# A change to a kernel

A Trainium2 kernel in raw Bass. Each change is traced through the code before it is run; then its result is given, and at the end why.

## The inputs

From the reference program:

~~~python
D_MODEL = 1024
BATCH = 1
SEQ = 512
DEPTH = 2
HEAD_DIM = 64
Q_BLOCK = 128
ROPE_THETA = 10000.0
NORM_EPS = 1e-6
A_HEADS = 4
A_V_DIM = 2 * HEAD_DIM
B_HEADS = 8
B_PATTERNS = ((128, 1), (512, 4), (2048, 16))
C_HEADS = 4
C_NOPE_DIM = 64
C_ROPE_DIM = 32
C_V_DIM = 128
C_Q_RANK = 384
C_KV_RANK = 256
D_HEADS = 4
D_HEAD_DIM = 128
MIX_WIDTH = A_HEADS * A_V_DIM + B_HEADS * HEAD_DIM
EVEN_WIDTHS = (A_HEADS * 2 * HEAD_DIM, A_HEADS * 2 * HEAD_DIM, A_HEADS * A_V_DIM,
               B_HEADS * HEAD_DIM, B_HEADS * HEAD_DIM, B_HEADS * HEAD_DIM)
ODD_WIDTHS = (C_Q_RANK, C_KV_RANK, C_ROPE_DIM,
              D_HEADS * D_HEAD_DIM, D_HEADS * D_HEAD_DIM, D_HEADS * D_HEAD_DIM)
EVEN_IN = 3072
ODD_IN = 2208
D_FF = 2816
CONV_WIDTH = 3
N_EVEN = (DEPTH + 1) // 2
N_ODD = DEPTH // 2
kernel_name = "hybrid_diff_dilated_mla_stickbreak_trunk"
_drawn_inputs = setup_inputs
def setup_inputs(seed: int = 0) -> dict:
    key = jax.random.key(seed)
    ks = iter(jax.random.split(key, 32))
    def dense(shape, fan_in):
        return jax.random.normal(next(ks), shape, jnp.float32) * (fan_in ** -0.5)
    def gain(shape):
        return 1.0 + 0.02 * jax.random.normal(next(ks), shape, jnp.float32)
    def small(shape, std):
        return std * jax.random.normal(next(ks), shape, jnp.float32)
    return {
        "x": jax.random.normal(next(ks), (BATCH, SEQ, D_MODEL), jnp.float32),
        "mix_norm_g": gain((DEPTH, D_MODEL)),
        "ffn_norm_g": gain((DEPTH, D_MODEL)),
        "final_norm_g": gain((D_MODEL,)),
        "ab_w_in": dense((N_EVEN, D_MODEL, EVEN_IN), D_MODEL),
        "a_lambda_q1": small((N_EVEN, HEAD_DIM), 0.1),
        "a_lambda_k1": small((N_EVEN, HEAD_DIM), 0.1),
        "a_lambda_q2": small((N_EVEN, HEAD_DIM), 0.1),
        "a_lambda_k2": small((N_EVEN, HEAD_DIM), 0.1),
        "a_subln_g": gain((N_EVEN, A_V_DIM)),
        "ab_w_out": dense((N_EVEN, MIX_WIDTH, D_MODEL), MIX_WIDTH),
        "cd_w_in": dense((N_ODD, D_MODEL, ODD_IN), D_MODEL),
        "c_q_norm_g": gain((N_ODD, C_Q_RANK)),
        "c_w_uq": dense((N_ODD, C_Q_RANK, C_HEADS * (C_NOPE_DIM + C_ROPE_DIM)), C_Q_RANK),
        "c_kv_norm_g": gain((N_ODD, C_KV_RANK)),
        "c_w_ukv": dense((N_ODD, C_KV_RANK, C_HEADS * (C_NOPE_DIM + C_V_DIM)), C_KV_RANK),
        "cd_w_out": dense((N_ODD, MIX_WIDTH, D_MODEL), MIX_WIDTH),
        "ffn_w_up": dense((DEPTH, D_MODEL, 2 * D_FF), D_MODEL),
        "ffn_conv_w": dense((DEPTH, CONV_WIDTH, D_FF), CONV_WIDTH),
        "ffn_conv_b": small((DEPTH, D_FF), 0.01),
        "ffn_w_down": dense((DEPTH, D_FF, D_MODEL), D_FF),
    }
def setup_inputs(seed=0):
    import zlib
    import numpy as np
    out = dict(_drawn_inputs(seed))
    spreads = {}
    factors = {'ffn_norm_g': 2.963,
     'final_norm_g': 2.995,
     'a_lambda_q1': 8.0,
     'a_subln_g': 4.072,
     'c_q_norm_g': 8.0,
     'c_kv_norm_g': 8.0,
     'ffn_conv_b': 8.0}
    for name, (base, spread) in spreads.items():
        noise = np.random.default_rng([zlib.crc32(name.encode()), seed]).standard_normal(out[name].shape)
        drawn = base * np.exp(spread * noise) if base else spread * noise
        out[name] = __import__('jax').numpy.asarray(drawn.astype(out[name].dtype))
    for name, factor in factors.items():
        out[name] = (out[name] * factor).astype(out[name].dtype)
    return out
~~~

## The kernel

This version passes the check below. Parts that the changes do not touch are left out, as marked.

~~~python
import math
from contextlib import ExitStack
import concourse.bass as bass
from concourse import mybir
SEQ, DM, DFF = 512, 1024, 2816
NT = SEQ // 128
KT = DM // 128
FT = DFF // 128
UNIT = 2048
LO_COLS = 512
REGION = 17024
PAIRS = FT // 2
LAST = PAIRS - 1
# ... lines 14 to 33 left out
def trunk_program(nc, x_in, weights, consts, masks, vectors, gains, out):
    f32, f32r, bf16 = mybir.dt.float32, mybir.dt.float32r, mybir.dt.bfloat16
    ACT, ALU, AX = mybir.ActivationFunctionType, mybir.AluOpType, mybir.AxisListType
    ds = bass.ds
    n_tiles = W_ALL
    with ExitStack() as ctx:
        def sb(name, shape, dt=f32):
            return ctx.enter_context(nc.sbuf_tensor(name, shape, dt))
        def sem(name):
            return ctx.enter_context(nc.semaphore(name))
        x = sb("x", [128, NT, DM])
        hT_hi = sb("hT_hi", [128, KT, SEQ], f32r)
# ... lines 46 to 52 stand in the diff
        y = region[:, 0:12288].rearrange("p (t n) -> p t n", t=NT)
        act = region[:, 0:FT * SEQ].rearrange("p (j n) -> p j n", j=FT)
        final = region[:, 0:4096].rearrange("p (t n) -> p t n", t=NT)
        dk = region[:, 0:2048].rearrange("p (c n) -> p c n", c=4)
        c_tok = region[:, 4096:6784].rearrange("p (t n) -> p t n", t=NT)
        kr = c_tok[:, :, 640:672]
        o_C = region[:, 4096:6144].rearrange("p (t n) -> p t n", t=NT)
        dv = region[:, 6784:8832].rearrange("p (t n) -> p t n", t=NT)
# ... lines 61 to 73 left out
        qk = sb("qk", [128, 4, SEQ])
# ... lines 75 to 114 left out
        spare_at = nc.sbuf_base
        spare = sb("spare", [128, 1536])
        def at(name, shape, offset, dt=f32r):
            return nc.alloc_sbuf_tensor_at(name, shape, dt, offset=offset)
        xn_at, act_end = region_at + 4 * REGION, region_at + 4 * FT * SEQ
        T_PLACES = ((xn_at, xn_at + 4096), (xn_at + 8192, cst_at + 4 * C_CMUL), (act_end, act_end + 4096))
# ... lines 121 to 137 stand in the diff
        w_loaded = [sem("w_loaded0"), sem("w_loaded1")]
        w_hi_ready, w_lo_ready, mm_done = sem("w_hi_ready"), sem("w_lo_ready"), sem("mm_done")
        first_loaded, warm_ready = sem("first_loaded"), sem("warm_ready")
        first_high, first_low, scale_ready = sem("first_high"), sem("first_low"), sem("scale_ready")
        masks_ready, ones_ready, out_low = sem("masks_ready"), sem("ones_ready"), sem("out_low")
        first_out_high, first_out_low = sem("first_out_high"), sem("first_out_low")
        first_copied, whole_copied = sem("first_copied"), sem("whole_copied")
        lam_dots, lam_exps = sem("lam_dots"), sem("lam_exps")
        x_done = sem("x_done")
        ss_ready, var_ready, sd_ready = sem("ss_ready"), sem("var_ready"), sem("sd_ready")
        src_ready = sem("src_ready")
        turned, turn_hi, turn_lo = sem("turned"), sem("turn_hi"), sem("turn_lo")
        part_low, part_sum = sem("part_low"), sem("part_sum")
        head_high, head_low = sem("head_high"), sem("head_low")
        rope_ready, qk_turned, qT_ready, kT_ready = sem("rope_ready"), sem("qk_turned"), sem("qT_ready"), sem("kT_ready")
        scores_ready, max_ready, exp_ready, mult_ready = sem("scores_ready"), sem("max_ready"), sem("exp_ready"), sem("mult_ready")
        pT_ready, pT_copied, pv_ready, o_ready = sem("pT_ready"), sem("pT_copied"), sem("pv_ready"), sem("o_ready")
# ... lines 155 to 164 stand in the diff
        o_hi = sem("o_hi")
        half_turned, half_hi, half_lo, early_added = sem("half_turned"), sem("half_hi"), sem("half_lo"), sem("early_added")
        d_k, latent_sum, dv_copied, c_copied, c_squared, c_turned, c_hi, c_lo, q_scaled, kv_scaled, c_roped = (
            sem(n) for n in ("d_k", "latent_sum", "dv_copied", "c_copied", "c_squared", "c_turned", "c_hi", "c_lo",
                             "q_scaled", "kv_scaled", "c_roped"))
        d_q, d_scores, d_soft, d_sp, d_arg, d_exp, d_turned, d_copied, d_pv, d_out = (
            sem(n) for n in ("d_q", "d_scores", "d_soft", "d_sp", "d_arg", "d_exp", "d_turned", "d_copied", "d_pv", "d_out"))
        front_added, front_squared, front_scaled, rstd_ready = (
            sem(n) for n in ("front_added", "front_squared", "front_scaled", "rstd_ready"))
        act_own, dve_own, pool_own = sem("act_own"), sem("dve_own"), sem("pool_own")
        block = ctx.enter_context(nc.Block())
        class Own:
            def __init__(self, eng, steps):
                self.eng, self.steps, self.n, self.shift = eng, steps, 0, 0
            def mark(self, ins):
                ins.then_inc(self.steps, 1)
                self.n += 1
                return self.n
            def wait(self, value):
                self.eng.wait_ge(self.steps, self.shift + value)
            def link(self, ins):
                self.wait(self.mark(ins))
# ... lines 187 to 201 left out
        PLAIN_TURN, MLP_TURN = (0, 2, 4, 6), (0, 2, 4, 0)
# ... lines 203 to 227 left out
        def _(sp):
            def load(m, slot, used=UNIT):
                sp.dma_start(w_raw[:, slot, 0:used], weights[m, :, 0:used]).then_inc(w_loaded[slot], 16)
            sp.dma_start(cst[:, 0:C_CMUL], consts[:, 0:C_CMUL]).then_inc(ident_loaded, 16)
            sp.dma_start(w_raw[:, 0, 0:768], weights[0, :, 0:768]).then_inc(first_loaded, 16)
            sp.dma_start(w_raw[:, 0, 768:IN_COLS], weights[0, :, 768:IN_COLS]).then_inc(w_loaded[0], 16)
# ... lines 234 to 240 left out
            with sp.Fori(1, n_tiles // 2) as j:
                for slot in range(2):
                    sp.wait_ge(w_lo_ready, 2 * j + slot - 1)
                    sp.dma_start(w_raw[:, slot, :].unsqueeze(1),
                                 weights[ds(2 * j + slot, 1), :, :].rearrange("m p n -> p m n"))\
                      .then_inc(w_loaded[slot], 16)
# ... lines 247 to 259 left out
        def _(pool):
# ... lines 261 to 281 left out
            def rope_tile(g, t, first=False):
# ... lines 283 to 293 left out
                pool.tensor_tensor(q_dst, t1[:, 0:2, :], t2[:, 0:2, :], ALU.add).then_inc(rope_ready, 1)
                pool.tensor_tensor(k_dst, t1[:, 2:4, :], t2[:, 2:4, :], ALU.add).then_inc(rope_ready, 1)
# ... lines 296 to 311 left out
            for c in range(0, 1024, LO_COLS):
                cols = slice(c, c + LO_COLS)
                ins = pool.tensor_tensor(w_lo[:, W_OUT0 % 2, cols], w_raw[:, W_OUT0 % 2, cols],
                                         w_hi[:, W_OUT0 % 2, cols].bitcast(f32), ALU.subtract)
            ins.then_inc(first_out_low, 1)
            rope_group(7)
# ... lines 318 to 323 stand in the diff
                        pool.wait_ge(w_hi_ready, 2 * i + (n0 + half + 1))
                        for a in (0, 512):
                            low(w_lo[:, half, a:a + 512], w_raw[:, half, a:a + 512], w_hi[:, half, a:a + 512])
# ... lines 327 to 338 stand in the diff
            split_range(W_DN0, W_C + 2)
            split_lo(W_C + 2, (W_C + 2) % 2, 1440, 480)
            split_lo(W_UQ, W_UQ % 2, 1152, 384)
            split_lo(W_UKV, W_UKV % 2, 1536)
            pool.wait_ge(c_copied, 8)
            kr4 = kr.unsqueeze(2)
            t1 = c_tmp[:, 0, 0:128].rearrange("p (t d) -> p t d", t=NT).unsqueeze(2)
            t2 = c_tmp[:, 1, 0:128].rearrange("p (t d) -> p t d", t=NT).unsqueeze(2)
            c4, s4 = cos32.unsqueeze(2), sin32.unsqueeze(2)
# ... lines 348 to 352 left out
            pool.tensor_copy(k4[:, :, :, 64:96], kr4.broadcast_to([128, NT, 4, 32])).then_inc(c_roped, 1)
            for t in range(NT):
# ... lines 355 to 357 left out
                c4, s4 = (tab[:, t, :].unsqueeze(1).broadcast_to([128, 4, 32]) for tab in (cos32, sin32))
# ... lines 359 to 364 left out
            pool.tensor_tensor(w_lo[:, W_OUT1 % 2, 1536:UNIT], w_raw[:, W_OUT1 % 2, 1536:UNIT],
                               w_hi[:, W_OUT1 % 2, 1536:UNIT].bitcast(f32), ALU.subtract).then_inc(w_lo_ready, 1)
# ... lines 367 to 370 left out
        def _(sc):
            own = Own(sc, act_own)
            def split_hi(slot, fill, used=UNIT):
                sc.wait_ge(w_loaded[slot], 16 * fill)
                sc.activation(w_hi[:, slot, 0:used], w_raw[:, slot, 0:used], ACT.Copy).then_inc(w_hi_ready, 1)
            def split_piece(m, a, b, last):
                sc.wait_ge(w_loaded[m % 2], 16 * (m // 2 + 1))
# ... lines 378 to 385 left out
            def split_after_in_loop(i, n0):
                sc.wait_ge(mm_done, 8 * i + 4 * (n0 + 1))
# ... lines 388 to 414 left out
                              accum_out=ss[:, t:t + 1]).then_inc(ss_ready, 1)
            turns = [0]
            def turn_tile(t, banks=PLAIN_TURN):
                for g in range(2):
# ... lines 419 to 426 stand in the diff
                      .then_inc(raw_copied[l], 1)
            def turn():
                for t in range(NT):
                    turn_tile(t)
                turns[0] += 1
            def norm(k, n):
# ... lines 433 to 443 left out
                if before_mlp:
                    copy_raw(k // 2, 0, turns[0])
                square(k, 3)
                root(k, 3, eps[:, 0:1])
                sc.wait_ge(mm_done, 4 * n + B_FREE)
                split_hi((n + 1) % 2, (n + 1) // 2 + 2)
                turn_tile(2)
# ... lines 451 to 458 stand in the diff
                              ps[:, bank, :].rearrange("p (j n) -> p j n", j=4), ACT.Copy).then_inc(half_hi, 1)
            def late_half(l):
                n0, place = (W_OUT1, 0) if l else (W_OUT0, 4)
                for t in range(NT):
                    if t == 3:
                        sc.wait_ge(mm_done, 4 * (n0 + 2))
                        split_hi((n0 + 1) % 2, (n0 + 1) // 2 + 2)
                    half_high((5, 9)[l] + t, t, place, t)
            def head_highs(g, between=None):
                for m in range(2):
# ... lines 469 to 472 left out
                    sc.activation(q_split[rows, m, :], ps[rows, 2, :], ACT.Copy, scale=0.125).then_inc(head_high, 1)
                    sc.wait_ge(qk_turned, 2 * g + 2)
                    sc.activation(k_high[rows, m, :], ps[rows, 1, :], ACT.Copy).then_inc(head_high, 1)
                    sc.wait_ge(head_high, 6 * g + 3 * m + 2)
                    sc.activation(k_high[other, m, :], k_high[rows, m, :].bitcast(f32), ACT.Copy).then_inc(head_high, 1)
# ... lines 478 to 499 left out
            def copy_pair(g, i):
# ... lines 501 to 504 left out
                sc.activation(probsT[:, i % 2, 0:w], ps[:, MIX_BANK[i], 0:w], ACT.Copy).then_inc(pT_copied, 2)
# ... lines 506 to 526 left out
            def copy_turned(g, k):
# ... lines 528 to 531 left out
                sc.activation(probsT[:, m, 0:w], ps[:, 2 + m, 0:w], ACT.Copy).then_inc(pT_copied, 1)
# ... lines 533 to 581 left out
            def mlp(l, n0):
                n1 = n0 + FT
                def gate_start(i, s, source):
                    col = V_CONV + l * FT * 4 + 4 * s
                    sc.activation(qk[:, s, :], source, ACT.Identity, scale=vec[:, ds(8 * i + (col + 2), 1)],
                                  bias=vec[:, ds(8 * i + (col + 3), 1)]).then_inc(conv_started[l], 1)
                def silu(i):
                    for s in range(2):
                        sc.wait_ge(conv_done[l], 2 * i + s + 1)
                        sc.activation(qk[:, s, :], qk[:, s, :], ACT.Silu).then_inc(silu_ready[l], 1)
                def block_high(i, half):
# ... lines 593 to 624 stand in the diff
                        sc.preload_act_table_set("sqrt_and_others")
                        split_after(n1 - 1)
                        load_gain()
# ... lines 628 to 643 stand in the diff
                    sc.activation(hT_hi[:, 4 * slot + u0:4 * slot + u0 + count, :], act[:, ds(kt, count), :], ACT.Copy)\
                      .then_inc(act_hi[l], count)
                sc.wait_ge(mm_done, 4 * n1)
                halves(0, 4, 1)
                for j in range(4):
                    sc.wait_ge(mm_done, 4 * (n1 + j + 1))
                    split_hi(j % 2, (n1 + j) // 2 + 2)
# ... lines 651 to 655 left out
                with sc.Fori(0, 2) as i:
                    for b in range(2):
                        sc.wait_ge(mm_done, 8 * i + 4 * (n1 + b + 5))
                        split_hi(b, i + ((n1 + 4) // 2 + 2))
                        halves(0, 8 * i + (2 + 4 * b), b)
                sc.wait_ge(mm_done, 4 * (n1 + 9))
# ... lines 662 to 681 left out
            sc.wait_ge(w_loaded[0], 16)
            sc.activation(w_hi[:, 0, 768:IN_COLS], w_raw[:, 0, 768:IN_COLS], ACT.Copy).then_inc(w_hi_ready, 1)
# ... lines 684 to 723 left out
            def d_query(h):
                sc.wait_ge(mm_done, 4 * ((W_DQK, W_DQK + 1, W_D23, W_D23 + 1)[h]) + 2)
                sc.activation(qk[:, h, :], ps[:, (0, 2, 4, 4)[h], :], ACT.Copy, scale=128 ** -0.5).then_inc(d_q, 1)
# ... lines 727 to 743 left out
            def out_high(n):
                p, i, m, w = d_unit(n)
                sc.wait_ge(d_pv, n + 2)
                sc.activation(oT_hi[:, 2 * p:2 * p + 2, i * 128:(i + 1) * 128],
                              ps[:, 6 + n // 2 % 2, 0:256].rearrange("p (m q) -> p m q", m=2), ACT.Copy).then_inc(o_hi, 1)
# ... lines 749 to 835 left out
        def _(ve):
# ... lines 837 to 839 left out
            turns = [0]
# ... lines 841 to 853 left out
            def rsqrt(t):
                ve.wait_ge(sd_ready, roots[0])
                at = slice(t, t + 1)
# ... lines 857 to 882 left out
            def add_to_x(n, t):
                ve.wait_ge(mm_done, 4 * n + X_STEPS[t])
                part = x[:, t, 512:1024]
                ve.tensor_tensor(part, part, ps[:, 4 + t, :], ALU.add).then_inc(x_done, 1)
            def add_last_quarter(n):
                ve.wait_ge(x_done, norm_base(4) + NT)
                ve.wait_ge(mm_done, 4 * n + X_STEPS[NT - 1] + 1)
                part = x[:, NT - 1, 768:1024]
# ... lines 891 to 951 left out
            def half_low(count, bank, place, t):
                ve.wait_ge(half_hi, count)
                hi = hT_hi[:, place:place + 4, t * 128:(t + 1) * 128]
                ve.tensor_tensor(hT_lo[:, place:place + 4, t * 128:(t + 1) * 128],
                                 ps[:, bank, :].rearrange("p (j n) -> p j n", j=4), hi.bitcast(f32),
                                 ALU.subtract).then_inc(half_lo, 1)
            def add_early(n0, f, bank=None):
                c, t = f // 4, f % 4
                ve.wait_ge(mm_done, 4 * n0 + f + 1)
                xs = x[:, t, 512 * c:512 * c + 512]
                ve.tensor_tensor(xs, xs, ps[:, bank or 4 + f % 2, :], ALU.add).then_inc(early_added, 1)
# ... lines 963 to 990 left out
            def combine(g, i):
# ... lines 992 to 998 left out
                ve.scalar_tensor_tensor(mix[:, i % 2, 0:w], probs[:, 1, 0:w], ratio[:, i:i + 1], probs[:, 0, 0:w],
                                        ALU.mult, ALU.add).then_inc(mix_ready, 1)
            def mixed_out(g, i):
# ... lines 1002 to 1004 left out
                ve.scalar_tensor_tensor(o_tmp[:, :], o, 1.0, o, ALU.mult, ALU.mult,
                                        accum_out=ss[:, ds(g + 4 * i, 1)]).then_inc(o_ready, 1)
# ... lines 1007 to 1063 left out
            def attention_c(h, g):
                for s in range(2):
# ... lines 1066 to 1068 left out
                    ve.tensor_copy(qk[0:96, 2 + s, :], ps[0:96, 5 + 2 * s, :]).then_inc(kT_ready, 1)
# ... lines 1070 to 1076 left out
                    f = EARLY_FILL[g].get(k)
                    if f is not None:
                        add_early(W_OUT1, f)
            def late_first(n, t):
                ve.wait_ge(mm_done, 4 * n + (1, 2, 3, 6)[t])
# ... lines 1082 to 1088 stand in the diff
                        col = V_CONV + l * FT * 4 + 4 * s
                        ve.wait_ge(conv_started[l], 2 * i + s + 1)
                        own.link(ve.scalar_tensor_tensor(qk[:, s, 1:SEQ], sources[s][:, 0:SEQ - 1],
                                                         vec[:, ds(8 * i + (col + 1), 1)], qk[:, s, 1:SEQ],
                                                         ALU.mult, ALU.add))
# ... lines 1094 to 1131 stand in the diff
                        ve.wait_ge(act_hi[l], u + 2)
                        ve.tensor_tensor(hT_lo[:, u:u + 2, :], act[:, u:u + 2, :], hT_hi[:, u:u + 2, :].bitcast(f32),
# ... lines 1134 to 1170 stand in the diff
                    end()
                pair(LAST, last=True)
                def lows_of(done, u0, kt, slot, count=4):
                    ve.wait_ge(act_hi[l], done)
                    places = slice(4 * slot + u0, 4 * slot + u0 + count)
                    ve.tensor_tensor(hT_lo[:, places, :], act[:, ds(kt, count), :], hT_hi[:, places, :].bitcast(f32),
                                     ALU.subtract).then_inc(act_lo[l], count)
# ... lines 1178 to 1183 left out
                ve.wait_ge(mm_done, 4 * (n1 + 5) + 2)
                for t in range(NT):
                    part = x[:, t, 0:512]
# ... lines 1187 to 1207 left out
            def first_part_low(cols, made):
                ve.tensor_tensor(w_lo[:, 0, cols], w_raw[:, 0, cols], w_hi[:, 0, cols].bitcast(f32),
                                 ALU.subtract).then_inc(made, 1)
            ve.wait_ge(first_loaded, 16)
            ve.tensor_copy(w_hi[:, 0, 0:768], w_raw[:, 0, 0:768]).then_inc(first_high, 1)
# ... lines 1213 to 1220 left out
            ve.wait_ge(w_loaded[1], 16)
            ve.tensor_copy(w_hi[:, 1, 0:IN_COLS], w_raw[:, 1, 0:IN_COLS]).then_inc(w_hi_ready, 1)
# ... lines 1223 to 1237 left out
            ve.sem_inc(scale_ready, 1)
# ... lines 1239 to 1242 left out
            def rope(t):
# ... lines 1244 to 1250 left out
                ve.tensor_tensor(stage_q(t), t1[:, 0:2, :], t2[:, 0:2, :], ALU.add).then_inc(rope_ready, 1)
                ve.tensor_tensor(stage_k(t), t1[:, 2:4, :], t2[:, 2:4, :], ALU.add).then_inc(rope_ready, 1)
# ... lines 1253 to 1255 left out
            own.wait(2)
# ... lines 1257 to 1299 left out
            def copy_low_out(n):
                p, i, m, w = d_unit(n)
                ve.wait_ge(o_hi, n // 2 + 1)
                at = (slice(2 * p, 2 * p + 2), slice(i * 128, (i + 1) * 128))
# ... lines 1304 to 1346 left out
            for t in range(NT):
# ... lines 1348 to 1353 left out
                if t < 3:
                    ve.wait_ge(w_hi_ready, W_OUT1 + 1)
                    part = slice(512 * t, 512 * t + 512)
# ... lines 1357 to 1373 left out
            for t in range(NT):
# ... lines 1375 to 1384 left out
                at = slice(t, t + 1)
# ... lines 1386 to 1394 left out
        def _(pe):
# ... lines 1396 to 1398 left out
            turns = [0]
# ... lines 1400 to 1421 left out
            def last_two(n, a_part, b_part, b_ready=None, a_bank=4, a_ready=None):
                for step in ("A0", "A1", "A2", "B0", "B1", "A3", "x0", "B2", "x1", "B3"):
# ... lines 1424 to 1428 left out
                    k0, first = a_part if step[0] == "A" else b_part
# ... lines 1430 to 1555 left out
            def project_late(l):
                n0, place, last_group = (W_OUT1, 0, 9) if l else (W_OUT0, 4, 7)
# ... lines 1558 to 1581 left out
            def part(g, u):
                if u % 4 == 0:
                    pe.wait_ge(w_lo_ready, 2 * g + (u // 4 + 1))
                if u < 2:
                    pe.wait_ge(part_sum, 4 * (g - 1) + (u - 1))
                elif u < 6:
                    pe.wait_ge(part_low, 4 * (g - 1) + (u - 1))
                else:
                    pe.wait_ge(part_sum, 4 * (g - 1) + (u - 5))
                part_product(g, u, 4 + u % 2, (0, 1, 2), True, True)
# ... lines 1592 to 1736 left out
            def mlp(l, n0):
                n1 = n0 + FT
                def weights_of(half, name):
                    if name in ("A11", "A12", "A22", "S1"):
                        j = ("A11", "A12", "A22", "S1").index(name)
                        return tuple(w[:, half, 512 * j:512 * j + 512] for w in (w_hi, w_lo))
                    j = ("S2", "S3", "S4").index(name)
                    return tuple(w[half][:, 512 * j:512 * j + 512] for w in (s_hi, s_lo))
                def moving(name):
                    if name in ("T1", "T2", "T4"):
                        j = ("T1", "T2", "T4").index(name)
# ... lines 1748 to 1755 stand in the diff
                    for k in range(4):
                        for n, (w, t) in enumerate(((wh, th), (wh, tl), (wl, th))):
                            ins = pe.matmul(ps[:, 4 * half + bank, col:col + 256], w[:, 128 * k:128 * k + 128], t[:, k, :],
# ... lines 1759 to 1785 stand in the diff
                    block_tile(i, 0)
                    block_tile(i, 1)
                block_tile(LAST, 0)
                block_tile(LAST, 1, last=True)
                def down_tile(slot, parts, last, wait_w, wait_lo):
                    pe.wait_ge(w_lo_ready, wait_w)
                    pe.wait_ge(act_lo[l], wait_lo)
                    for c, units, first, stop, incs in parts:
                        for t in range(NT):
                            for u in units:
                                for n, (h, w) in enumerate(PASSES):
                                    ins = pe.matmul(ps[:, 4 * c + t, :], h[:, 4 * slot + u, t * 128:(t + 1) * 128],
                                                    w[:, slot, u * 512:(u + 1) * 512],
                                                    start=first and u == units[0] and n == 0,
                                                    stop=stop and u == units[-1] and n == 2)
# ... lines 1801 to 1809 stand in the diff
                                  2 * i + (n1 + b + 2), 8 * i + 4 * (b + 2))
                down_tile(1, [(0, (0, 1), False, True, (0, 0, 0, 2)), (1, (2, 3), True, False, (0, 0, 0, 2))],
                          False, n1 + 6, 24)
                for j in (6, 7, 8):
                    down_tile(j % 2, [(1, four, False, False, every)], False, n1 + j + 1, 4 * (j + 1))
                pe.wait_ge(act_lo[l], 40)
                last_two(n1 + 9, (4, False), (0, False), lambda: pe.wait_ge(act_lo[l], 44))
# ... lines 1817 to 1841 left out
            pe.wait_ge(first_low, 1)
# ... lines 1843 to 1900 left out
            def latent(what, parts):
# ... lines 1902 to 1904 left out
                for part in parts:
                    if t == 0:
                        pe.wait_ge(w_lo_ready, n + part + 1)
# ... lines 1908 to 1917 left out
                    ins.then_inc((mm_done, latent_sum)[part], 1)
# ... lines 1919 to 2118 left out
~~~

## The check

Each version is built for the chip and then run in the instruction-level simulator with its race detector on. The run must end, and the outputs must be finite and agree with the reference within bounds. A version can fail by a data race, a semaphore race, a deadlock, NaN or inf, wrong values, a read of memory that it has not written, or a refusal by the build. The simulator fills memory that was never written with NaN and refuses most reads of bytes that still belong to an earlier tile. The race detector takes semaphore waits and drains, with what follows from them, as order. Queue order serves between TensorE's matmuls and transposes, except in the row-tile case below; on another engine it does not order a compute instruction's write after an earlier compute instruction's read, whatever the distance. It also counts as data races, when nothing orders them, two engines on one PSUM bank and 32-partition quadrant, reads included; two matmuls from different row tiles of one tiling mode into one bank and quadrant; and two Pool instructions in which different Q7 cores both read or both write the same 16 partitions, the cores being counted from each operand's start partition. A wait on an engine's compute instruction covers its earlier compute instructions. Most reads of SBUF or PSUM bytes last written under another tensor's name are refused, padding included.

## Change 1, to the kernel above

~~~diff
--- before.py
+++ after.py
@@ -46,7 +46,6 @@
         hT_lo = sb("hT_lo", [128, KT, SEQ], f32r)
         w_raw = sb("w_raw", [128, 2, UNIT])
         w_hi = sb("w_hi", [128, 2, UNIT], f32r)
-        w_lo_at = nc.sbuf_base
         w_lo = sb("w_lo", [128, 2, UNIT], f32r)
         region_at = nc.sbuf_base
         region = sb("region", [128, REGION])
@@ -121,17 +120,16 @@
         t_hi = [at(f"t_hi{j}", [128, 4, 256], a) for j, (a, b) in enumerate(T_PLACES)]
         t_lo = [at(f"t_lo{j}", [128, 4, 256], b) for j, (a, b) in enumerate(T_PLACES)]
         t_raw = [at(f"t_raw{j}", [128, 4, 256], b, f32) for j, (a, b) in enumerate(T_PLACES)]
-        z = region[:, 13312:15104]
+        u2, u4_u3 = region[:, 13312:13568], region[:, 13568:14080]
         p1 = (region[:, 15104:15360], vec[:, 0:256])
         S_PLACES = ((region_at + 4 * 15360, late_at), (late_at + 4 * 1536, spare_at))
         s_hi = [at(f"s_hi{j}", [128, 1536], a) for j, (a, b) in enumerate(S_PLACES)]
         s_lo = [at(f"s_lo{j}", [128, 1536], b) for j, (a, b) in enumerate(S_PLACES)]
         s_raw = [at(f"s_raw{j}", [128, 1536], b, f32) for j, (a, b) in enumerate(S_PLACES)]
-        s1_raw = [at(f"s1_raw{j}", [128, 512], w_lo_at + 4 * (UNIT * j + 1536), f32) for j in range(2)]
         raw_h = region[:, 14 * SEQ:FT * SEQ].rearrange("p (j n) -> p j n", j=KT)
         t3_raw = region[:, 12 * SEQ:14 * SEQ].rearrange("p (k n) -> p k n", k=4)
-        z1, z2 = z[:, 512:1024], z[:, 0:512]
         ps = ctx.enter_context(nc.psum_tensor("ps", [128, 8, 512], f32))
+        ps_flat = ps[:, :, :].rearrange("p b n -> p (b n)")
         x_loaded = [sem(f"x_loaded{t}") for t in range(NT)]
         ident_loaded, cst_loaded, vec_loaded, mask_loaded = sem("ident_loaded"), sem("cst_loaded"), sem("vec_loaded"), sem("mask_loaded")
         gain_loaded, out_stored = sem("gain_loaded"), sem("out_stored")
@@ -155,10 +153,12 @@
         mix_ready = sem("mix_ready")
         conv_started, conv_done, silu_ready = [[sem(f"{n}{l}") for l in range(2)] for n in
                                                ("conv_started", "conv_done", "silu_ready")]
-        raw_copied, t_summed, t_high, t_low = [[sem(f"{n}{l}") for l in range(2)] for n in
-                                               ("raw_copied", "t_summed", "t_high", "t_low")]
-        s_summed, s_high, s_low, s4_low = [[sem(f"{n}{l}") for l in range(2)] for n in
-                                           ("s_summed", "s_high", "s_low", "s4_low")]
+        raw_copied, t_summed, t_high, t12_low, t43_low = [[sem(f"{n}{l}") for l in range(2)] for n in
+                                                          ("raw_copied", "t_summed", "t_high", "t12_low", "t43_low")]
+        a21_ready, s1_ready, s_summed, s_high, s_low, s1_low = [[sem(f"{n}{l}") for l in range(2)] for n in
+                                                                ("a21_ready", "s1_ready", "s_summed", "s_high", "s_low",
+                                                                 "s1_low")]
+        rows_free = [sem(f"rows_free{l}") for l in range(2)]
         product_done, p1_copied, combined, act_done = [[sem(f"{n}{l}") for l in range(2)] for n in
                                                        ("product_done", "p1_copied", "combined", "act_done")]
         act_hi, act_lo = [[sem(f"{n}{l}") for l in range(2)] for n in ("act_hi", "act_lo")]
@@ -318,6 +318,9 @@
             def low(dst, raw, high):
                 return pool.tensor_tensor(dst, raw, high.bitcast(f32), ALU.subtract)
             def block_lows(l, n0):
+                for j in range(2):
+                    pool.wait_ge(t_high[l], j + 1)
+                    low(t_lo[j][:, :, :], t_raw[j][:, :, :], t_hi[j][:, :, :]).then_inc(t12_low[l], 1)
                 with pool.Fori(1, PAIRS) as i:
                     for half in range(2):
                         tile = 2 * i + (half - 2)
@@ -327,12 +330,10 @@
                         pool.wait_ge(s_summed[l], tile + 1)
                         low(w_lo[:, half, 1024:1536], w_raw[:, half, 1024:1536], w_hi[:, half, 1024:1536])\
                           .then_inc(w_lo_ready, 1)
-                        pool.wait_ge(s_high[l], 2 * tile + 1)
-                        low(w_lo[:, half, 1536:UNIT], s1_raw[half][:, :], w_hi[:, half, 1536:UNIT]).then_inc(s_low[l], 1)
-                        pool.wait_ge(s_high[l], 2 * tile + 2)
-                        for a, made in ((1024, s4_low[l]), (0, s_low[l]), (512, s_low[l])):
+                        for a, highs in ((0, 3), (512, 4), (1024, 4)):
+                            pool.wait_ge(s_high[l], 4 * tile + highs)
                             low(s_lo[half][:, a:a + 512], s_raw[half][:, a:a + 512], s_hi[half][:, a:a + 512])\
-                              .then_inc(made, 1)
+                              .then_inc(s_low[l], 1)
             pool.wait_ge(w_lo_ready, W_OUT0 + 1)
             split_range(W_OUT0 + 1, W_UP0 + 2)
             block_lows(0, W_UP0)
@@ -419,8 +420,8 @@
                     sc.wait_ge(turned, 8 * turns[0] + 2 * t + g + 1)
                     sc.activation(hT_hi[:, 4 * g:4 * g + 4, t * 128:(t + 1) * 128],
                                   ps[:, banks[t] + g, :].rearrange("p (j n) -> p j n", j=4), ACT.Copy).then_inc(turn_hi, 1)
-            def copy_raw(l, t, before):
-                for g in range(2):
+            def copy_raw(l, t, before, groups=(0, 1)):
+                for g in groups:
                     sc.wait_ge(turn_lo, 8 * before + 2 * t + g + 1)
                     sc.activation(raw_h[:, 4 * g:4 * g + 4, t * 128:(t + 1) * 128],
                                   ps[:, MLP_TURN[t] + g, :].rearrange("p (j n) -> p j n", j=4), ACT.Copy)\
@@ -451,8 +452,9 @@
                 turn_tile(3, MLP_TURN if before_mlp else PLAIN_TURN)
                 turns[0] += 1
                 if before_mlp:
-                    for t in (2, 1, 3):
-                        copy_raw(k // 2, t, turns[0] - 1)
+                    copy_raw(k // 2, 1, turns[0] - 1)
+                    for t in (2, 3):
+                        copy_raw(k // 2, t, turns[0] - 1, (0,))
             def half_high(count, bank, place, t):
                 sc.wait_ge(half_turned, count)
                 sc.activation(hT_hi[:, place:place + 4, t * 128:(t + 1) * 128],
@@ -593,32 +595,43 @@
                     sc.wait_ge(mm_done, 8 * i + 4 * (n0 + half - 1))
                     sc.wait_ge(w_loaded[half], 16 * i + 16 * (n0 // 2 + 1))
                     sc.activation(w_hi[:, half, 0:1536], w_raw[:, half, 0:1536], ACT.Copy).then_inc(w_hi_ready, 1)
+                def stage_a21(i, half, first=False):
+                    sc.wait_ge(w_loaded[half], 16 * i + 16 * (n0 // 2 + 1))
+                    if not first:
+                        sc.wait_ge(s1_low[l], 2 * i + (half - 2))
+                    sc.activation(ps[:, 4 * half + 3, :], w_raw[:, half, 1536:UNIT], ACT.Copy).then_inc(a21_ready[l], 1)
                 def sum_highs(i, half):
+                    s1, s2 = ps[:, 4 * half + 3, :], ps[:, 7 - 4 * half, :]
+                    sc.wait_ge(s1_ready[l], 2 * i + (half - 1))
+                    sc.activation(w_hi[:, half, 1536:UNIT], s1, ACT.Copy).then_inc(s_high[l], 1)
                     sc.wait_ge(s_summed[l], 2 * i + (half - 1))
-                    sc.activation(w_hi[:, half, 1536:UNIT], s1_raw[half][:, :], ACT.Copy).then_inc(s_high[l], 1)
-                    sc.activation(s_hi[half][:, :], s_raw[half][:, :], ACT.Copy).then_inc(s_high[l], 1)
+                    sc.activation(s_hi[half][:, 0:512], s2, ACT.Copy).then_inc(s_high[l], 1)
+                    sc.activation(s_raw[half][:, 0:512], s2, ACT.Copy).then_inc(s_high[l], 1)
+                    sc.activation(s_hi[half][:, 512:1536], s_raw[half][:, 512:1536], ACT.Copy).then_inc(s_high[l], 1)
                 def copy_p1(i, half):
-                    sc.wait_ge(product_done[l], 4 * i + (2 * half - 3))
+                    sc.wait_ge(product_done[l], 6 * i + (3 * half - 5))
                     sc.activation(p1[half], ps[:, 4 * half + 3, 0:256], ACT.Copy).then_inc(p1_copied[l], 1)
                 def first_highs():
-                    sc.wait_ge(act_done[l], 2)
-                    sc.wait_ge(product_done[l], 4 * LAST)
+                    sc.wait_ge(act_done[l], 4)
+                    sc.wait_ge(rows_free[l], 1)
                     for u in (0, 2):
                         sc.activation(hT_hi[:, u:u + 2, :], act[:, u:u + 2, :], ACT.Copy).then_inc(act_hi[l], 2)
-                def pair(i, last=False):
+                def pair(i, first=False, last=False):
+                    stage_a21(i, 1, first)
                     block_high(i, 1)
                     copy_p1(i, 0)
                     sum_highs(i, 1)
                     if last:
                         split_after(n1 - 2)
                     else:
+                        stage_a21(i + 1, 0)
                         block_high(i + 1, 0)
                     copy_p1(i, 1)
+                    sc.wait_ge(combined[l], 2 * i - 1)
+                    for s in range(2):
+                        gate_start(i, s, ps[:, s, :])
                     if not last:
                         sum_highs(i + 1, 0)
-                    sc.wait_ge(combined[l], 2 * i + 1)
-                    for s in range(2):
-                        gate_start(i, s, (z1, z2)[s])
                     silu(i)
                     if last:
                         first_highs()
@@ -628,16 +641,18 @@
                 for j, summed in enumerate((1, 3, 4)):
                     sc.wait_ge(t_summed[l], summed)
                     sc.activation(t_hi[j][:, :, :], t_raw[j][:, :, :], ACT.Copy).then_inc(t_high[l], 1)
+                stage_a21(1, 0, first=True)
                 for s in range(2):
                     sc.wait_ge(mm_done, 4 * n0 + 2 * s + 2)
                     gate_start(0, s, ps[:, 6 + s, :])
                 block_high(1, 0)
+                silu(0)
                 sum_highs(1, 0)
-                silu(0)
                 sc.wait_ge(t_summed[l], 4)
                 sc.wait_ge(mm_done, 4 * (n0 + 2))
                 sc.activation(hT_hi[:, 0:4, 256:512], t3_raw, ACT.Copy).then_inc(t_high[l], 1)
-                with sc.Fori(1, LAST) as i:
+                pair(1, first=True)
+                with sc.Fori(2, LAST) as i:
                     pair(i)
                 pair(LAST, last=True)
                 def halves(u0, kt, slot, count=4):
@@ -1082,7 +1097,6 @@
                 part = x[:, t, 0:512]
                 ve.tensor_tensor(part, part, ps[:, t, :], ALU.add)
             def mlp(l, n0):
-                ve.sem_inc(combined[l], 1)
                 n1 = n0 + FT
                 def convolve(i, sources):
                     for s in range(2):
@@ -1094,38 +1108,42 @@
                         ve.scalar_tensor_tensor(qk[:, s, 2:SEQ], sources[s][:, 0:SEQ - 2], vec[:, ds(8 * i + col, 1)],
                                                 qk[:, s, 2:SEQ], ALU.mult, ALU.add).then_inc(conv_done[l], 1)
                 def block_sums(i, half):
-                    a11, a12, a22, a21 = (w_raw[:, half, 512 * j:512 * j + 512] for j in range(4))
-                    s1, (s2, s3, s4) = s1_raw[half][:, :], (s_raw[half][:, 512 * j:512 * j + 512] for j in range(3))
+                    a11, a12, a22 = (w_raw[:, half, 512 * j:512 * j + 512] for j in range(3))
+                    s1, s2 = ps[:, 4 * half + 3, :], ps[:, 7 - 4 * half, :]
+                    ve.wait_ge(a21_ready[l], 2 * i + (half - 1))
+                    own.link(ve.tensor_tensor(s1, s1, a22, ALU.add))
+                    if not (isinstance(i, int) and i == 1 and half == 0):
+                        ve.wait_ge(p1_copied[l], 2 * i + (half - 2))
+                    ins = ve.tensor_tensor(s2, s1, a11, ALU.subtract)
+                    ins.then_inc(s1_ready[l], 1)
+                    ve.wait_ge(s1_ready[l], 2 * i + (half - 1))
                     ve.wait_ge(mm_done, 8 * i + 4 * (n0 + half - 1))
-                    ve.wait_ge(w_loaded[half], 16 * i + 16 * (n0 // 2 + 1))
-                    first = own.mark(ve.tensor_tensor(s1, a21, a22, ALU.add))
-                    ve.tensor_tensor(s3, a11, a21, ALU.subtract)
-                    own.wait(first)
-                    own.link(ve.tensor_tensor(s2, s1, a11, ALU.subtract))
-                    ve.tensor_tensor(s4, a12, s2, ALU.subtract).then_inc(s_summed[l], 1)
-                def two(bank):
-                    return ps[:, bank, :].rearrange("p (a n) -> p a n", a=2)
-                def combine_block(i, half, last=False):
+                    ve.tensor_tensor(s_raw[half][:, 512:1024], a22, s2, ALU.subtract)
+                    ve.tensor_tensor(s_raw[half][:, 1024:1536], a12, s2, ALU.subtract).then_inc(s_summed[l], 1)
+                def first_low(i, half):
+                    ve.wait_ge(s_high[l], 8 * i + (4 * half - 7))
+                    ve.tensor_tensor(w_lo[:, half, 1536:UNIT], ps[:, 4 * half + 3, :],
+                                     w_hi[:, half, 1536:UNIT].bitcast(f32), ALU.subtract).then_inc(s1_low[l], 1)
+                def combine_block(i, half):
                     b = 4 * half
-                    if not last:
-                        ve.wait_ge(product_done[l], 4 * i + (2 * half - 2))
-                    else:
-                        ve.wait_ge(mm_done, 4 * n1)
+                    u4, u3 = u4_u3[:, 0:256], u4_u3[:, 256:512]
+                    ve.wait_ge(product_done[l], 6 * i + (3 * half - 4))
                     ve.wait_ge(p1_copied[l], 2 * i + (half - 1))
-                    own.link(ve.tensor_tensor(z[:, 512:1536].rearrange("p (a n) -> p a n", a=2)[:, :, 0:256], two(b),
-                                              p1[half].unsqueeze(1).broadcast_to([128, 2, 256]), ALU.add))
+                    ve.tensor_tensor(ps[:, b, 0:256], ps[:, b, 0:256], p1[half], ALU.add)
+                    own.link(ve.tensor_tensor(u2, ps[:, b, 256:512], p1[half], ALU.add))
+                    ve.wait_ge(product_done[l], 6 * i + (3 * half - 3))
+                    own.link(ve.tensor_tensor(u4_u3.rearrange("p (a n) -> p a n", a=2),
+                                              ps[:, b + 1, :].rearrange("p (a n) -> p a n", a=2),
+                                              u2.unsqueeze(1).broadcast_to([128, 2, 256]), ALU.add))
+                    own.link(ve.tensor_tensor(ps[:, b + 1, 256:512], ps[:, b + 1, 0:256], u3, ALU.add))
                     ve.wait_ge(mm_done, 8 * i + 4 * (n0 + half + 1))
-                    u34 = z[:, 1280:1792].rearrange("p (a n) -> p a n", a=2)
-                    own.link(ve.tensor_tensor(u34, two(b + 1),
-                                              z[:, 1024:1280].unsqueeze(1).broadcast_to([128, 2, 256]), ALU.add))
-                    ve.tensor_tensor(z[:, 0:1536].rearrange("p (a n) -> p a n", a=2)[:, :, 0:256], two(b + 2), u34, ALU.add)
-                    ve.tensor_tensor(z[:, 256:512], ps[:, b + 1, 256:512], z[:, 1280:1536], ALU.add)\
+                    ve.tensor_tensor(ps_flat[:, 512 * b + 256:512 * b + 768], ps[:, b + 2, :], u4_u3, ALU.add)\
                       .then_inc(combined[l], 1)
                 def multiply(i):
-                    ve.wait_ge(combined[l], 2 * i + 2)
+                    ve.wait_ge(combined[l], 2 * i)
                     for s in range(2):
                         ve.wait_ge(silu_ready[l], 2 * i + s + 1)
-                        ve.tensor_tensor(act[:, ds(2 * i + s, 1), :], (z1, z2)[s].unsqueeze(1), qk[:, s:s + 1, :],
+                        ve.tensor_tensor(act[:, ds(2 * i + s, 1), :], ps[:, 4 + s:5 + s, :], qk[:, s:s + 1, :],
                                          ALU.mult).then_inc(act_done[l], 1)
                 def first_lows():
                     for u in (0, 2):
@@ -1134,37 +1152,49 @@
                                          ALU.subtract).then_inc(act_lo[l], 2)
                 def pair(i, last=False):
                     block_sums(i, 1)
+                    first_low(i, 1)
+                    combine_block(i, 0)
                     if not last:
                         block_sums(i + 1, 0)
-                    combine_block(i, 0)
-                    convolve(i, (z1, z2))
-                    if last:
+                    convolve(i, (ps[:, 0, :], ps[:, 1, :]))
+                    if not last:
+                        first_low(i + 1, 0)
+                    else:
                         first_lows()
-                    combine_block(i, 1, last)
+                    combine_block(i, 1)
                     multiply(i)
-                ve.wait_ge(raw_copied[l], 8)
-                b11, b12, b21, b22 = (raw_h[:, 4 * k:4 * k + 4, 256 * t:256 * t + 256] for k in range(2) for t in range(2))
-                first = own.mark(ve.tensor_tensor(t_raw[0][:, :, :], b12, b11, ALU.subtract))
-                own.wait(first)
-                ve.sem_inc(t_summed[l], 1)
-                ve.tensor_tensor(t3_raw, b22, b12, ALU.subtract).then_inc(t_summed[l], 1)
-                own.link(ve.tensor_tensor(t_raw[1][:, :, :], b22, t_raw[0][:, :, :], ALU.subtract))
-                ve.sem_inc(t_summed[l], 1)
-                ve.tensor_tensor(t_raw[2][:, :, :], b21, t_raw[1][:, :, :], ALU.subtract).then_inc(t_summed[l], 1)
-                for j in range(3):
-                    ve.wait_ge(t_high[l], j + 1)
-                    ve.tensor_tensor(t_lo[j][:, :, :], t_raw[j][:, :, :], t_hi[j][:, :, :].bitcast(f32), ALU.subtract)\
-                      .then_inc(t_low[l], 1)
+                def turned_of(t, g):
+                    return ps[:, MLP_TURN[t] + g, :].rearrange("p (j n) -> p j n", j=4)
+                def part(tile, t):
+                    return tile[:, :, 128 * t:128 * t + 128]
+                b11, b12, b21 = (raw_h[:, 4 * k:4 * k + 4, 256 * t:256 * t + 256] for k, t in ((0, 0), (0, 1), (1, 0)))
+                t1_raw, t2_raw, t4_raw = (t[:, :, :] for t in t_raw)
+                ve.wait_ge(raw_copied[l], 6)
+                for t in range(2):
+                    ins = ve.tensor_tensor(part(t1_raw, t), turned_of(2 + t, 0), part(b11, t), ALU.subtract)
+                ins.then_inc(t_summed[l], 1)
+                for t in range(2):
+                    ins = ve.tensor_tensor(part(t3_raw, t), turned_of(2 + t, 1), part(b12, t), ALU.subtract)
+                ins.then_inc(t_summed[l], 1)
+                ve.wait_ge(t_summed[l], 1)
+                for t in range(2):
+                    ins = ve.tensor_tensor(part(t2_raw, t), turned_of(2 + t, 1), part(t1_raw, t), ALU.subtract)
+                ins.then_inc(t_summed[l], 1)
+                ve.wait_ge(t_summed[l], 3)
+                ve.tensor_tensor(t4_raw, b21, t2_raw, ALU.subtract).then_inc(t_summed[l], 1)
+                ve.wait_ge(t_high[l], 3)
+                ve.tensor_tensor(t_lo[2][:, :, :], t4_raw, t_hi[2][:, :, :].bitcast(f32), ALU.subtract).then_inc(t43_low[l], 1)
                 convolve(0, (ps[:, 6, :], ps[:, 7, :]))
                 block_sums(1, 0)
+                first_low(1, 0)
                 for s in range(2):
                     ve.wait_ge(silu_ready[l], s + 1)
                     ve.wait_ge(mm_done, 4 * (n0 + 1) + 2 * s + 2)
-                    ins = ve.tensor_tensor(act[:, s:s + 1, :], ps[:, 4 + s:5 + s, :], qk[:, s:s + 1, :], ALU.mult)
-                ins.then_inc(combined[l], 1)
+                    ve.tensor_tensor(act[:, s:s + 1, :], ps[:, 4 + s:5 + s, :], qk[:, s:s + 1, :], ALU.mult)\
+                      .then_inc(act_done[l], 1)
                 ve.wait_ge(t_high[l], 4)
                 ve.tensor_tensor(hT_lo[:, 0:4, 256:512], t3_raw, hT_hi[:, 0:4, 256:512].bitcast(f32), ALU.subtract)\
-                  .then_inc(t_low[l], 1)
+                  .then_inc(t43_low[l], 1)
                 with ve.Fori(1, LAST) as i:
                     end = own.loop(i - 1, LAST - 1, 10)
                     pair(i)
@@ -1748,8 +1778,8 @@
                         return t_hi[j][:, :, :], t_lo[j][:, :, :]
                     k, t = {"B11": (0, 0), "T3": (0, 256), "B21": (4, 0), "B22": (4, 256)}[name]
                     return tuple(h[:, k:k + 4, t:t + 256] for h in (hT_hi, hT_lo))
-                PARTS = {1: ("A11", "B11", 3, 0), 2: ("A12", "B21", 0, 0), 3: ("S4", "B22", 2, 256),
-                         4: ("A22", "T4", 2, 0), 5: ("S1", "T1", 1, 256), 6: ("S2", "T2", 0, 256), 7: ("S3", "T3", 1, 0)}
+                PARTS = {1: ("A11", "B11", 3, 0), 2: ("A12", "B21", 0, 0), 3: ("S4", "B22", 2, 0),
+                         4: ("A22", "T4", 2, 256), 5: ("S1", "T1", 1, 0), 6: ("S2", "T2", 0, 256), 7: ("S3", "T3", 1, 256)}
                 def product(half, p):
                     left, right, bank, col = PARTS[p]
                     (wh, wl), (th, tl) = weights_of(half, left), moving(right)
@@ -1759,27 +1789,31 @@
                                             start=k == 0 and n == 0, stop=k == 3 and n == 2)
                     return ins
                 def block_tile(i, half, first=False, last=False):
-                    pe.wait_ge(combined[l], 2 * i + (half - 1))
+                    if half:
+                        pe.wait_ge(act_done[l], 2 * i)
+                    else:
+                        pe.wait_ge(conv_done[l], 2 * i)
                     pe.wait_ge(w_lo_ready, 2 * i + (n0 + half + 1))
+                    pe.wait_ge(s1_low[l], 2 * i + (half - 1))
                     product(half, 1).then_inc(product_done[l], 1)
-                    product(half, 2)
-                    for p in (7, 3, 5, 6, 4) if last else (3, 5, 6, 4, 7):
-                        if p == 3:
-                            pe.wait_ge(s4_low[l], 2 * i + (half - 1))
-                        elif p in (5, 6, 7):
-                            pe.wait_ge(s_low[l], 6 * i + 3 * (half - 2) + (p - 4))
-                        if first and p != 3:
-                            pe.wait_ge(t_low[l], {5: 1, 6: 2, 4: 3, 7: 4}[p])
+                    for p in (7, 2, 5, 6, 4, 3) if last else (2, 5, 6, 4, 7, 3):
+                        if p in (6, 7, 3):
+                            pe.wait_ge(s_low[l], 6 * i + 3 * (half - 2) + {6: 1, 7: 2, 3: 3}[p])
+                        if first and p in (5, 6):
+                            pe.wait_ge(t12_low[l], p - 4)
+                        elif first and p in (4, 7):
+                            pe.wait_ge(t43_low[l], {4: 1, 7: 2}[p])
                         ins = product(half, p)
-                        if p == (7 if last else 6):
+                        if last and p == 7:
+                            ins.then_inc(rows_free[l], 1)
+                        elif p == 6 or p == (4 if last else 7):
                             ins.then_inc(product_done[l], 1)
                     ins.then_inc(mm_done, 4)
                 first_tile(n0, l)
                 pe.wait_ge(w_lo_ready, n0 + 2)
-                pe.wait_ge(raw_copied[l], 4)
+                pe.wait_ge(t_summed[l], 3)
                 for s in range(2):
                     channels(1, s, ps[:, 4 + s:5 + s, :], True)
-                pe.wait_ge(raw_copied[l], 8)
                 block_tile(1, 0, first=True)
                 block_tile(1, 1)
                 with pe.Fori(2, LAST) as i:
@@ -1801,9 +1835,9 @@
                             if incs[t]:
                                 ins.then_inc(mm_done, incs[t])
                 every, four = (1, 1, 1, 1), (0, 1, 2, 3)
-                pe.wait_ge(combined[l], 2 * LAST + 1)
+                pe.wait_ge(conv_done[l], 2 * PAIRS)
                 down_tile(0, [(0, four, True, False, every)], False, n1 + 1, 4)
-                pe.wait_ge(combined[l], 2 * LAST + 2)
+                pe.wait_ge(act_done[l], 2 * PAIRS)
                 with pe.Fori(0, 2) as i:
                     for b in range(2):
                         down_tile(1 - b, [(0, four, False, False, every)], False,
~~~

### Trace

1. Hunks in order.
- SBUF names: `z`, `s1_raw` and `w_lo_at` go; `u2` and `u4_u3` lie in `region`; `ps_flat` views PSUM.
- Semaphores: `t_low` becomes `t12_low`/`t43_low`; `a21_ready`, `s1_ready`, `s1_low` and `rows_free` are added; `s4_low` goes.
- Pool: makes T1/T2 lows; S lows now wait `s_high` at 4 per tile; the S1 low moves to Vector.
- Scalar, `copy_raw`/norm: groups 1 of t=2,3 stay in PSUM.
- Scalar, mlp: `stage_a21` copies A21 into bank 4*half+3; `sum_highs` reads S1 from there and S2 from bank 7-4*half; the order of `pair` changes.
- Vector: S1 and S2 in PSUM, combination in place in PSUM, `multiply` and `convolve` from PSUM.
- PE: new columns in `PARTS`, new product order, new waits.

2. Is any Vector operand pair illegal? S1 takes `s1` (PSUM) and `a22` (SBUF). S2 takes `s1` and `a11`. S3 and S4 take one SBUF operand and S2. The combine steps take `ps` with `p1`, `u2`, `u3` or `u4_u3`. `multiply` takes `ps` with `qk`. Each has one PSUM tensor input, so the Trainium skill's PSUM limit holds. Writes are fp32. Legal.

3. Is the arithmetic right? S3 = A22-S2 equals A11-A21, because S2 = A21+A22-A11. P2 is at bank b columns 0:256, P6 at 256:512, P5 and P7 in bank b+1, P3 and P4 in bank b+2. `u2` = P1+P6, `u4_u3` = (P5+u2, P7+u2). Bank b+1 256:512 becomes P5+u3 = C22. The flat add at 512b+256 gives P3+u4 = C12 in bank b and P4+u3 = C21 in bank b+1. Bank b is channel 0 and bank b+1 channel 1, which is how `convolve` and `multiply` read them. Values agree.

4. Do the counts meet? Number tiles T = 2i+half-1. `copy_p1` waits `6 * i + (3 * half - 5)` = 3T-2: 1 for T=1, 4 for T=2. `combine_block` waits 3T-1 and 3T. PE increments `product_done` after P1, after P6, and after P7 (after P4 in the last tile, where P7 raises `rows_free`). So three per tile always. `s_high` is four per tile: Vector waits 4T-3, Pool 4(T-1)+3 and +4. `s_low` arrives in order S2, S3, S4, and PE asks 1, 2, 3 for p=6, 7, 3. `act_done` is 2 per pair from pair 0, and `block_tile(i, 1)` waits 2i. `conv_done` 2i likewise. Counts agree.

5. Does a cycle arise? Pair i: `block_sums(i,1)` needs A21 of T=2i and `p1_copied` 2i-1; Scalar issues `stage_a21(i,1)` and `copy_p1(i,0)` first. `block_sums(i+1,0)` on Vector follows `combine_block(i,0)` and needs `stage_a21(i+1,0)` and `copy_p1(i,1)`, both before Scalar's wait on `combined` 2i-1. PE's tile (i,1) P1 needs `act_done` 2i from the previous pair. No cycle is seen.

6. Does PE overwrite live banks? Tile (i,0) writes banks 0 to 2 after `conv_done` 2i, which covers Vector's reads and, through `conv_started`, the gate reads. Tile (i,1) writes 4 to 6 after `act_done`. P1 goes to bank 4*half+3 after `s1_low` T, which follows Scalar's S1 read and Vector's own. While `combine_block` works in bank b, PE has already moved to P4 or P7; while it works in bank b+1, PE is at P3 in bank b+2. Clear.

7. Opening turn: PE's `channels` into banks 4 and 5 waits `t_summed` 3, after Vector's reads of `turned_of`; Scalar's group 0 reads were covered by `raw_copied` 6. `stage_a21(1, 0, first=True)` writes bank 3, which `copy_raw(.., 1, ..)` read on Scalar itself. Between them Scalar waits `t_summed`, which Vector raises after `raw_copied` 6. So here Scalar's write after its own read is ordered through Vector. `block_sums(1,0)` writes S2 into bank 7 after `convolve(0)` read it; `own.link` on S1 covers that read.

8. The same question for the other staging writes. Tile T has S2 in bank `7 - 4 * half`. The next tile, of the other half, stages A21 in its `4 * half + 3`. For T=(1,0) S2 is in bank 7, and `stage_a21(1, 1, True)` writes bank 7. For T=(i,1) S2 is in bank 3, and `stage_a21(i + 1, 0)` writes bank 3. Same 512 columns both times.
Vector's reads of S2 are finished: Scalar waited `s_summed` T in `sum_highs`, and also `s1_low` T outside the first case.
Scalar itself reads that bank: `sc.activation(s_hi[half][:, 0:512], s2, ACT.Copy)` and `sc.activation(s_raw[half][:, 0:512], s2, ACT.Copy)`. What orders these two reads before the staging write on Scalar?

9. Case T=(i,1), i=2. `sum_highs(2,1)` gives `s_high` 13 (the S1 copy), 14 and 15 (the reads of S2), 16. Directly after comes `stage_a21(3,0)`, which waits `w_loaded[0]` and `s1_low` 2*3+0-2 = 4. `s1_low` 4 comes from `first_low(2,1)`, which waited `s_high` 8*2+4-7 = 13. That covers the S1 copy only, not 14 and 15.
`w_loaded[0]` concerns weight n0+6, whose load waits `w_lo_ready` n0+5, the lows of weight n0+4 = tile (2,0). Pool made those before it waited on any `s_high` of (2,1). So this does not cover them either.

10. Case T=(1,0). After `sum_highs(1,0)` Scalar waits `t_summed` 4 and `mm_done` 4*(n0+2), then writes the T3 high. `t_summed` 4 precedes `block_sums(1,0)` on Vector. `mm_done` 4*(n0+2) ends the `channels` products, before `block_tile(1,0)` needs any S low. Then `stage_a21(1, 1, first=True)` skips `s1_low` and waits only `w_loaded[1]` for weight n0+3, released by the lows of n0+1. None follows `s_high` 2 or 3. The reads and the staging write are unordered.

11. Does the Scalar queue itself order them? The queue is strict FIFO by the Trainium skill's TensorE page, but the check counts no queue order for a compute instruction's write after an earlier compute instruction's read outside TensorE. Nothing else waits on `s_high` from Scalar in the printed lines. This holds at every tile boundary.

12. Weighing: operands, arithmetic, counts, PE bank order and progress close. The defect is the A21 staging write over S2 while Scalar's own two copies of S2 are not covered by any wait. It is present on every schedule, first at `stage_a21(1, 1, True)` on bank 7 in layer 0. Data flow would likely still give right numbers, so the forecast is a data race reported by the detector.

Verdict before the run: it fails with a data race (chance of passing: 10 in 100).

### Result

The version failed with a data race.

~~~text
RaceCondition: Single-core race (core 0)
WRITE(t_lo0_57) without proper synchronization with prior op READ(t_raw0_60) which is DVE instruction #425, but this WRITE is only synchronized with DVE instructions through #422.
Prior Instruction I-2936 : DVE TensorTensor wait:S[t_summed0]>=1 out=[dt.float32@t_raw1_61_set:[[1024, 128], [256, 4], [1, 128]]] in=[dt.float32@ps_set+2560:[[4096, 128], [1, 512]], dt.float32@t_raw0_60_set:[[1024, 128], [256, 4], [1, 128]]] op=AluOpType.subtract 
Current Instruction I-327 :  PL TensorTensor wait:S[t_high0]>=1 out=[dt.float32r@t_lo0_57_set:[[1024, 128], [1, 1024]]] in=[dt.float32@t_raw0_60_set:[[1024, 128], [1, 1024]], dt.float32@t_hi0_54_set:[[1024, 128], [1, 1024]]] op=AluOpType.subtract  update:S[t12_low0]++1
~~~

## Trying a fix

The message sets Pool's write of `t_lo0`, behind `t_high0` >= 1, against DVE #425, the first T2 subtraction, which reads `t_raw0`; Pool knows DVE only through #422, the end of T1. `t_lo[j]` and `t_raw[j]` share bytes. The change moved T1's low to Pool's `block_lows`, whose `t_high` 1 follows `t_summed` 1, before both T2 reads. Likewise `t_high` 2 follows `t_summed` 3, not T4's read of `t_raw[1]`. Pool must wait `t_summed` 3, then 4: `j + 3` at the one overwriting place. Steps 8 to 11 found the sibling: Scalar stages A21 over its own S2 reads. With T = 2i+half-1, those end at `s_high` 4(T-1)-1 = 8i+4half-9; `stage_a21` must wait it, except for T=1.

~~~diff
--- before.py
+++ after.py
@@ -321,4 +321,5 @@
                 for j in range(2):
                     pool.wait_ge(t_high[l], j + 1)
+                    pool.wait_ge(t_summed[l], j + 3)
                     low(t_lo[j][:, :, :], t_raw[j][:, :, :], t_hi[j][:, :, :]).then_inc(t12_low[l], 1)
                 with pool.Fori(1, PAIRS) as i:
@@ -600,4 +601,6 @@
                     if not first:
                         sc.wait_ge(s1_low[l], 2 * i + (half - 2))
+                    if half or not first:
+                        sc.wait_ge(s_high[l], 8 * i + (4 * half - 9))
                     sc.activation(ps[:, 4 * half + 3, :], w_raw[:, half, 1536:UNIT], ACT.Copy).then_inc(a21_ready[l], 1)
                 def sum_highs(i, half):
~~~

`t_summed` 3 and 4 put the reads of `t_raw[0]` and `t_raw[1]` before Pool's overwrites, and none of those sums waits for Pool. The staging waits ask 3, 7, 11 and so on, each the second S2 read of the preceding tile, already issued by Scalar, so no cycle arises. No increment is added, and Vector's ten links per pair still match. The remaining risk is a hazard involving left-out lines that the first race hid. Chance of passing: 82 in 100.

The patched version passed the check.

The pass bears out the reported cause: every Pool low now follows the last Vector read of its raw sum. Neither hunk was tested alone, and no run reported the staging fault. The patched version was not run on a chip. "the one overwriting place" holds only of the moved lows, since Vector's `t_lo[2]` also overwrites `t_raw[2]`, after `t_high` 3. The patch cures the fault, gives up only the overlap across these waits, and keeps the change.

## Why change 1 failed

An in-place overwrite has to wait for every reader of the old bytes on another engine. The copy that made the high part is one reader; the sum that uses the raw value next is another. Before the change Vector made the lows itself, and `own.link` on the T2 sum waited for the read that the message names.

The staging rule comes from the check: outside TensorE, queue order does not put a compute instruction's write after an earlier compute instruction's read, so Scalar has to wait for its own copies of S2. Before the change S2 lay in SBUF and Scalar staged nothing over it.

A chip would be exposed to the first fault too: the Trainium skill's overview page calls unsynchronised access to the same memory a real hazard, and T2 could take residues in place of T1 (not run).

The trace in hindsight. The outcome was reached by a wrong cause: the trace blamed A21 staging over S2 in PSUM, while the message names `t_lo0` over `t_raw0` in SBUF. Step 1 listed "makes T1/T2 lows" on Pool, and no later step traced it. Step 12 errs in "The defect is the A21 staging write over S2", as if it were the only one. The recounted values in steps 4 and 9 hold, including 13 against the S2 reads at 14 and 15.

The second fault was not reported in either run; it rests on steps 8 to 11. The patched version lacks it: its added wait `8 * i + (4 * half - 9)` is 3 for (1,1) and 15 for (3,0), covering both S2 copies, and only `stage_a21(1, 0, first=True)`, which has no preceding tile, skips it.

To carry over. When an in-place split, here `t_lo[j]` laid over `t_raw[j]`, moves to another engine, list every remaining reader of the raw bytes, and check that the overwrite is ordered after every one of them and not only after the copy that made the high part.
